# A change to a kernel

A Trainium2 kernel in Tile. Each change is traced through the code before it is run; then its result is given, and at the end why.

## The inputs

From the reference program:

~~~python
D_MODEL = 1024
BATCH = 1
SEQ = 512
DEPTH = 1
DEC_BATCH = 1
DEC_SEQ = 1024
PAST_LEN = 128
D_MIX = D_MODEL
D_ATTN = D_MIX // 2
D_POOL = D_MIX - D_ATTN
HEAD_DIM = 64
N_HEADS = D_ATTN // HEAD_DIM
N_KV_HEADS = 2
GROUP = N_HEADS // N_KV_HEADS
D_Q = N_HEADS * HEAD_DIM
D_KV = N_KV_HEADS * HEAD_DIM
POOL_WINDOWS = (2, 4, 8, 16)
N_POOL_GROUPS = len(POOL_WINDOWS)
POOL_GROUP_DIM = D_POOL // N_POOL_GROUPS
D_IN = D_Q + 2 * D_KV + D_POOL
D_FF = 4 * D_MODEL
GRID_W = 64
ROPE_THETA = 10000.0
Q_BLOCK = 128
EPS = 1e-6
N_MOD = 6
kernel_name = "hymba_attn_pool_encoder"
_first_inputs = setup_inputs
_drawn_inputs = setup_inputs
def setup_inputs(seed: int = 0) -> dict:
    key = jax.random.key(seed)
    ks = jax.random.split(key, 20)
    f32 = jnp.float32
    def nrm(k, shape, scale):
        return jax.random.normal(k, shape, f32) * scale
    def gain(k, shape):
        return 1.0 + 0.02 * jax.random.normal(k, shape, f32)
    return {
        "x_prompt": nrm(ks[0], (BATCH, SEQ, D_MODEL), 1.0),
        "x_sample": nrm(ks[1], (DEC_BATCH, DEC_SEQ, D_MODEL), 1.0),
        "c_prompt": nrm(ks[2], (BATCH, D_MODEL), 1.0),
        "c_sample": nrm(ks[3], (DEC_BATCH, D_MODEL), 1.0),
        "w_ada": nrm(ks[4], (DEPTH, D_MODEL, N_MOD * D_MODEL), 0.5 * D_MODEL ** -0.5),
        "b_ada": nrm(ks[5], (DEPTH, N_MOD * D_MODEL), 0.01),
        "g_pre_mix": gain(ks[6], (DEPTH, D_MODEL)),
        "g_post_mix": gain(ks[7], (DEPTH, D_MODEL)),
        "g_pre_mlp": gain(ks[8], (DEPTH, D_MODEL)),
        "g_post_mlp": gain(ks[9], (DEPTH, D_MODEL)),
        "w_in": nrm(ks[10], (DEPTH, D_MODEL, D_IN), D_MODEL ** -0.5),
        "g_q": gain(ks[11], (DEPTH, HEAD_DIM)),
        "g_k": gain(ks[12], (DEPTH, HEAD_DIM)),
        "w_pool": nrm(ks[13], (DEPTH, N_POOL_GROUPS, POOL_GROUP_DIM, POOL_GROUP_DIM), POOL_GROUP_DIM ** -0.5),
        "pool_scale": gain(ks[14], (DEPTH, D_POOL)),
        "w_out": nrm(ks[15], (DEPTH, D_MIX, D_MODEL), D_MIX ** -0.5),
        "w_ff1": nrm(ks[16], (DEPTH, D_MODEL, D_FF), D_MODEL ** -0.5),
        "w_ff2": nrm(ks[17], (DEPTH, D_FF, D_MODEL), D_FF ** -0.5),
    }
def setup_inputs(seed=0):
    import zlib
    import numpy as np
    out = dict(_first_inputs(seed))
    spreads = {}
    factors = {'b_ada': 3.901,
     'g_pre_mix': 8.0,
     'g_post_mix': 23.143,
     'g_pre_mlp': 98.729,
     'g_post_mlp': 105.773,
     'g_q': 118.64,
     'g_k': 121.396,
     'pool_scale': 68.161}
    for name, (base, spread) in spreads.items():
        noise = np.random.default_rng([zlib.crc32(name.encode()), seed]).standard_normal(out[name].shape)
        drawn = base * np.exp(spread * noise) if base else spread * noise
        out[name] = __import__('jax').numpy.asarray(drawn.astype(out[name].dtype))
    for name, factor in factors.items():
        out[name] = (out[name] * factor).astype(out[name].dtype)
    return out
def setup_inputs(seed=0):
    import zlib
    import numpy as np
    out = dict(_drawn_inputs(seed))
    spreads = {}
    factors = {'g_pre_mlp': 2.675, 'g_post_mlp': 2.771, 'g_q': 8.0, 'g_k': 8.0}
    for name, (base, spread) in spreads.items():
        noise = np.random.default_rng([zlib.crc32(name.encode()), seed]).standard_normal(out[name].shape)
        drawn = base * np.exp(spread * noise) if base else spread * noise
        out[name] = __import__('jax').numpy.asarray(drawn.astype(out[name].dtype))
    for name, factor in factors.items():
        out[name] = (out[name] * factor).astype(out[name].dtype)
    return out
~~~

## The kernel

This version passes the check below.

~~~python
from contextlib import ExitStack
import concourse.bass as bass
import concourse.tile as tile
from concourse import mybir
from concourse._compat import with_exitstack
F32 = mybir.dt.float32
F32R = mybir.dt.float32r
I32 = mybir.dt.int32
BF16 = mybir.dt.bfloat16
AF = mybir.ActivationFunctionType
AL = mybir.AluOpType
AX = mybir.AxisListType
PSUM = bass.MemoryType.PSUM
KB = 8
NFB = 32
EPS = 1e-6
MAGIC = float(0x5F3759DF)
V_GPM, V_GQM, V_GPL, V_GQL, V_PS, V_B, V_C = 0, 8, 16, 24, 32, 36, 84
NV = 100
def weave(fg, bgs):
    credit = [0.0] * len(bgs)
    for _ in fg:
        for i, (bg, rate) in enumerate(bgs):
            credit[i] += rate
            while credit[i] >= 1.0:
                credit[i] -= 1.0
                next(bg, None)
def drain(g):
    for _ in g:
        pass
def chain(*gs):
    for g in gs:
        yield from g
@with_exitstack
def hymba_encoder_layer(ctx, tc, xp, xs, ns_, vec, gqk, rope, edge, ident_in, w_ada_c,
                        w_in_k, w_in, w_pool, w_out, w_ff1, w_ff2, yp, ys):
    nc = tc.nc
    T = {0: 512, 1: 1024}
    NH = {0: 1, 1: 2}
    X = {0: xp, 1: xs}
    Y = {0: yp, 1: ys}
    def open_pool(name, bufs=1, **kw):
        g = tc.tile_pool(name=name, bufs=bufs, reuse_waits="tile", **kw)
        p = g.__enter__()
        return p, (lambda: g.__exit__(None, None, None))
    def open_each(prefix, n, **kw):
        ps = [open_pool(f"{prefix}{i}", **kw) for i in range(n)]
        def close():
            for _, c in reversed(ps):
                c()
        return [p for p, _ in ps], close
    const = ctx.enter_context(tc.tile_pool(name="const", bufs=1))
    rpool = ctx.enter_context(tc.tile_pool(name="rpool", bufs=2))
    st_p = ctx.enter_context(tc.tile_pool(name="stats", bufs=2))
    dram = ctx.enter_context(tc.tile_pool(name="dram", bufs=1, space=bass.MemoryType.DRAM))
    ps_mm = ctx.enter_context(tc.tile_pool(name="ps_mm", bufs=2, space=PSUM))
    ps_s = ctx.enter_context(tc.tile_pool(name="ps_s", bufs=1, space=PSUM))
    ps_t = ctx.enter_context(tc.tile_pool(name="ps_t", bufs=2, space=PSUM))
    ps_x = ctx.enter_context(tc.tile_pool(name="ps_x", bufs=1, space=PSUM))
    ps_m = ctx.enter_context(tc.tile_pool(name="ps_m", bufs=1, space=PSUM))
    q_d = {c: dram.tile([4, 64, 2, 2, T[c]], F32, name=f"q_d{c}") for c in (0, 1)}
    a_d = {c: dram.tile([4, 2, 2, 64, T[c]], F32, name=f"a_d{c}") for c in (0, 1)}
    p_d = {c: dram.tile([4, 128, T[c]], F32, name=f"p_d{c}") for c in (0, 1)}
    x1_d = {c: dram.tile([8, 128, T[c]], F32, name=f"x1_d{c}") for c in (0, 1)}
    dma = nc.sync.dma_start
    put = nc.scalar.dma_start
    vt = const.tile([128, NV], F32, name="vt")
    dma(vt, vec)
    ident = const.tile([128, 128], F32, name="ident")
    dma(ident, ident_in)
    ones = const.tile([128, 128], F32, name="ones")
    nc.vector.memset(ones, 1.0)
    mod = const.tile([128, 48, 2], F32, name="mod")
    a_mix = const.tile([128, KB, 2], F32, name="a_mix")
    a_mlp = const.tile([128, KB, 2], F32, name="a_mlp")
    gg_mix = const.tile([128, KB, 2], F32, name="gg_mix")
    gg_mlp = const.tile([128, KB, 2], F32, name="gg_mlp")
    edge_t = const.tile([128, 4, 2, 8], F32, name="edge_t")
    wp = const.tile([128, 4, 128], F32, name="wp")
    def bvec(off, n):
        return vt[:, off:off + n].unsqueeze(2).to_broadcast([128, n, 2])
    sc = const.tile([128, 2, KB], F32, name="sc")
    cvt = vt[:, V_C:V_C + 16].rearrange("p (c k) -> p c k", c=2)
    nc.scalar.activation(out=sc, in_=cvt, func=AF.Exp, scale=-1.0)
    nc.vector.tensor_scalar(sc, sc, 1.0, None, op0=AL.add)
    nc.vector.reciprocal(sc, sc)
    nc.vector.tensor_tensor(sc, sc, cvt, AL.mult)
    def load_raw(src, n=1024):
        r = rpool.tile([128, 1024], F32, tag="raw", name="raw")
        dma(r[:, :n], src)
        return r
    wp_ = [None]
    def load_w(src, n=1024, dst=None):
        r = load_raw(src, n)
        if dst is None:
            fh, fl = (wp_[0].tile([128, 1024], F32R, tag=t, name=t)[:, :n] for t in ("wh", "wl"))
        else:
            fh, fl = dst()
        nc.scalar.activation(out=fh, in_=r[:, :n], func=AF.Copy)
        nc.vector.tensor_tensor(fl, r[:, :n], fh.bitcast(F32), AL.subtract)
        return tuple(f.rearrange("p (k m) -> p k m", m=128) for f in (fh, fl))
    w_seq = []
    w_ready = []
    AHEAD = 2
    def next_w():
        while w_seq and len(w_ready) < AHEAD + 1:
            w_ready.append(load_w(*w_seq.pop(0)))
        return w_ready.pop(0)
    def mm_tile():
        return ps_mm.tile([128, 512], F32, tag="mm", name="mm")
    def block(ps, wh, wl, acts, ks=range(KB)):
        for i, k in enumerate(ks):
            ah, al = acts[k]
            nc.tensor.matmul(ps, lhsT=wh[:, k, :], rhs=ah, start=(i == 0), stop=False)
            nc.tensor.matmul(ps, lhsT=wh[:, k, :], rhs=al, start=False, stop=False)
            nc.tensor.matmul(ps, lhsT=wl[:, k, :], rhs=ah, start=False, stop=(i == len(ks) - 1))
            if i % 2 or i == len(ks) - 1:
                yield
    def rsqrt_small(out, ms, shape, pool, tag):
        t = pool.tile(shape, F32, tag=tag + "t", name="rs_t")
        nc.vector.tensor_scalar(out.bitcast(I32), ms.bitcast(I32), -0.5, MAGIC, op0=AL.mult, op1=AL.add)
        for _ in range(3):
            nc.vector.tensor_tensor(t, out, out, AL.mult)
            nc.vector.scalar_tensor_tensor(t, t, -0.5, ms, op0=AL.mult, op1=AL.mult)
            nc.vector.scalar_tensor_tensor(out, t, 1.5, out, op0=AL.add, op1=AL.mult)
    def norm_bc(ms, n=4):
        rs = st_p.tile([128, n], F32, tag="nv_rs", name="nv_rs")
        rsqrt_small(rs, ms, [128, n], st_p, "nv")
        r = ps_m.tile([128, n * 128], F32, tag="m", name="nv_r")
        for j in range(n):
            nc.tensor.matmul(r[:, j * 128:(j + 1) * 128], lhsT=rs[:, j:j + 1].to_broadcast([128, 128]),
                             rhs=ident, start=True, stop=True)
        rt = st_p.tile([128, n * 128], F32, tag="nv_R", name="nv_R")
        nc.scalar.activation(out=rt, in_=r, func=AF.Copy)
        return rt
    def square_sums(m, sq, first, last):
        n = m.shape[1]
        for j in range(n):
            nc.tensor.matmul(m[:, j, :], lhsT=sq[:, j * 128:(j + 1) * 128], rhs=ones[:, 0:m.shape[2]],
                             start=first and j == 0, stop=last and j == n - 1)
    def sums_tile(n=4):
        return ps_m.tile([128, n, 128], F32, tag="m", name="nv_m")
    def norm_sums(m):
        n = m.shape[1]
        ms = st_p.tile([128, n], F32, tag="nv_ms", name="nv_ms")
        nc.vector.tensor_scalar(ms, m[:, :, 0], 1.0 / 1024.0, EPS, op0=AL.mult, op1=AL.add)
        return norm_bc(ms, n)
    def norm_vec(sqs):
        m = sums_tile(sqs[0].shape[1] // 128)
        for i, sq in enumerate(sqs):
            square_sums(m, sq, i == 0, i == len(sqs) - 1)
        return norm_sums(m)
    def sumsq_add(ss, src, m, eng):
        sq = ss if m == 0 else st_p.tile([128, 512], F32, tag="sq", name="sq")[:, :src.shape[-1]]
        nc.scalar.activation(out=sq, in_=src, func=AF.Square)
        if 0 < m < KB - 1:
            eng.tensor_tensor(ss, ss, sq, AL.add)
        return sq
    def modulate(xt, R, a, sh, hh, hl):
        nc.vector.tensor_tensor(xt, xt, R, AL.mult)
        nc.scalar.activation(out=xt, in_=xt, func=AF.Identity, bias=sh, scale=a)
        nc.scalar.activation(out=hh, in_=xt, func=AF.Copy)
        nc.vector.tensor_tensor(hl, xt, hh.bitcast(F32), AL.subtract)
    def gemv_part(c, jb, r, cb, out):
        nc.vector.tensor_tensor_reduce(out=out, in0=r, in1=cb, op0=AL.mult, op1=AL.add,
                                       scale=1.0, scalar=0.0, accum_out=mod[:, jb, c:c + 1])
    def mod_mix(c, k):
        mc = mod[:, k:k + 9:8, c]
        nc.vector.tensor_tensor(mc, mc, vt[:, V_B + k:V_B + k + 9:8], AL.add)
        nc.vector.scalar_tensor_tensor(a_mix[:, k, c:c + 1], mod[:, 8 + k, c:c + 1], 1.0,
                                       vt[:, V_GPM + k:V_GPM + k + 1], op0=AL.add, op1=AL.mult)
    def gemv_cols(c, cb, lo=16, hi=48):
        for jb in range(lo, hi):
            r = load_raw(w_ada_c[jb])
            gemv_part(c, jb, r, cb, r)
            if jb % 8 == 7:
                j0 = jb - 7
                mc = mod[:, j0:j0 + 8, c]
                nc.vector.tensor_tensor(mc, mc, vt[:, V_B + j0:V_B + j0 + 8], AL.add)
                if j0 == 16:
                    nc.vector.tensor_tensor(gg_mix[:, :, c], mc, vt[:, V_GQM:V_GQM + 8], AL.mult)
                if j0 == 32:
                    nc.vector.scalar_tensor_tensor(a_mlp[:, :, c], mc, 1.0, vt[:, V_GPL:V_GPL + 8],
                                                   op0=AL.add, op1=AL.mult)
                if j0 == 40:
                    nc.vector.tensor_tensor(gg_mlp[:, :, c], mc, vt[:, V_GQL:V_GQL + 8], AL.mult)
            yield
    def make_cb(c, cb):
        for hf in range(2):
            m = ps_m.tile([128, 512], F32, tag="m", name="cbm")
            for k in range(4):
                kb = hf * 4 + k
                nc.tensor.matmul(m[:, k * 128:(k + 1) * 128],
                                 lhsT=sc[:, c, kb:kb + 1].to_broadcast([128, 128]), rhs=ident,
                                 start=True, stop=True)
            nc.scalar.activation(out=cb[:, hf * 512:(hf + 1) * 512], in_=m, func=AF.Copy)
    attc, attc_close = open_pool("attc", side="right")
    inp, inp_close = open_pool("inp", side="right")
    attp, attp_close = open_pool("attp", side="right")
    pq, pq_close = open_pool("pq", side="right")
    pa, pa_close = open_pool("pa")
    pb, pb_close = open_pool("pb")
    pc, pc_close = open_each("pc", 3)
    pd, pd_close = open_pool("pd")
    ac = {0: attp, 1: attc}
    vst = {c: ac[c].tile([128, T[c] // 128, 2, 2, 64], F32R, name=f"vst{c}") for c in (1, 0)}
    kst = {c: ac[c].tile([128, 2, T[c]], F32, name=f"kst{c}") for c in (1, 0)}
    cb0 = inp.tile([128, 1024], F32, name="cb0")
    tabs = inp.tile([128, 4, 8, 64], F32, name="tabs")
    def tmp(name, tag):
        return inp.tile([128, 512], F32, tag=tag, name=name, bufs=1 if tag == "ub" else 2)
    def setup_rest():
        dma(edge_t, edge)
        dma(wp.rearrange("p g d -> p (g d)"), w_pool)
        gt = tmp("gt", "y")
        dma(gt[:, 0:128], gqk.partition_broadcast(128))
        nc.vector.tensor_scalar(gt[:, 0:64], gt[:, 0:64], 0.125, None, op0=AL.mult)
        cst = tmp("cs", "t1")
        dma(cst, rope)
        cs = cst.rearrange("p (a b d) -> p a b d", a=2, b=8)
        def gb(lo):
            return gt[:, lo:lo + 32].unsqueeze(1).to_broadcast([128, 8, 32])
        for qk in range(2):
            o = 64 * qk
            nc.gpsimd.tensor_tensor(tabs[:, 2 * qk, :, 0:32], cs[:, 0], gb(o), AL.mult)
            nc.gpsimd.tensor_tensor(tabs[:, 2 * qk, :, 32:64], cs[:, 0], gb(o + 32), AL.mult)
            nc.gpsimd.tensor_scalar(tabs[:, 2 * qk + 1, :, 0:32], cs[:, 1], -1.0, None, op0=AL.mult)
            nc.gpsimd.tensor_tensor(tabs[:, 2 * qk + 1, :, 0:32], tabs[:, 2 * qk + 1, :, 0:32], gb(o + 32), AL.mult)
            nc.gpsimd.tensor_tensor(tabs[:, 2 * qk + 1, :, 32:64], cs[:, 1], gb(o), AL.mult)
    R_t = {}
    h_t = {}
    n_post = [0]
    s2 = ps_s.tile([128, 1024], F32, tag="s", name="s2")
    def pre_norm(hf):
        ms = st_p.tile([128, 4], F32, tag="pn_ms", name="pn_ms")
        for j in range(4):
            x = raw_tile()
            dma(x, ns_[hf * 4 + j])
            nc.scalar.activation(out=x, in_=x, func=AF.Square, accum_out=ms[:, j:j + 1])
            yield
        nc.vector.tensor_scalar(ms, ms, 1.0 / 1024.0, EPS, op0=AL.mult, op1=AL.add)
        R_t[1, hf] = norm_bc(ms)
        yield
    def raw_tile():
        return rpool.tile([128, 1024], F32, tag="raw", name="raw")
    def make_h(c, hf, pool):
        R = R_t[c, hf]
        for k in range(KB):
            hh = pool[k].tile([128, 512], F32R, name=f"hh{hf}_{k}")
            hl = pool[k].tile([128, 512], F32R, name=f"hl{hf}_{k}")
            if k % 2 == 0:
                x2 = raw_tile().rearrange("p (k t) -> p k t", k=2)
                dma(x2, X[c][k:k + 2, :, hf * 512:(hf + 1) * 512].rearrange("k p t -> p k t"))
            modulate(x2[:, k % 2], R, a_mix[:, k, c:c + 1], mod[:, k, c:c + 1], hh, hl)
            h_t[c, hf, k] = (hh, hl)
            yield
    def evac(ps, t=None):
        t = st_p.tile([128, 512], F32, tag="ss", name="xT") if t is None else t
        nc.scalar.activation(out=t, in_=ps, func=AF.Copy)
        return t
    def natural(xT, pool=None, tag="t", out=None):
        t = (pool or ps_t).tile([128, 512], F32, tag=tag, name="nat") if out is None else out
        for j in range(4):
            nc.tensor.transpose(t[:, j * 128:(j + 1) * 128], xT[:, j * 128:(j + 1) * 128], ident)
        return t
    def qk_post(c, hf, xT, blk):
        is_q = blk < 4
        n_post[0] += 1
        t = natural(xT, ps_m, "m") if n_post[0] % 2 else natural(xT, out=s2[:, 512:1024])
        yield
        sq = st_p.tile([128, 512], F32, tag="sq", name="sqh")
        nc.scalar.activation(out=sq, in_=t, func=AF.Square)
        ms = st_p.tile([128, 8], F32, tag="qms", name="qms")
        nc.vector.tensor_reduce(ms, sq.rearrange("p (g d) -> p g d", d=64), AX.X, AL.add)
        nc.vector.tensor_scalar(ms, ms, 1.0 / 64.0, EPS, op0=AL.mult, op1=AL.add)
        rs = st_p.tile([128, 8], F32, tag="qrs", name="qrs")
        rsqrt_small(rs, ms, [128, 8], st_p, "q")
        yield
        y = tmp("y", "y")
        nc.vector.tensor_tensor(y.rearrange("p (g d) -> p g d", d=64), t.rearrange("p (g d) -> p g d", d=64),
                                rs.unsqueeze(2).to_broadcast([128, 8, 64]), AL.mult)
        b0 = hf * 4
        tC = tabs[:, 0 if is_q else 2, b0:b0 + 4, :].unsqueeze(2).to_broadcast([128, 4, 2, 64])
        tS = tabs[:, 1 if is_q else 3, b0:b0 + 4, :].unsqueeze(2).to_broadcast([128, 4, 2, 64])
        t1, t2 = tmp("t1", "t1"), tmp("t2", "t2")
        y4, a4, b4 = (z.rearrange("p (j h d) -> p j h d", j=4, h=2) for z in (y, t1, t2))
        nc.vector.tensor_tensor(a4, y4, tC, AL.mult)
        nc.vector.tensor_tensor(b4[:, :, :, 0:32], y4[:, :, :, 32:64], tS[:, :, :, 0:32], AL.mult)
        nc.vector.tensor_tensor(b4[:, :, :, 32:64], y4[:, :, :, 0:32], tS[:, :, :, 32:64], AL.mult)
        nc.vector.tensor_tensor(t1, t1, t2, AL.add)
        yield
        tt = natural(t1)
        hl = inp.tile([128, 2, 512], F32R, tag="rh", name="rh", bufs=2)
        nc.scalar.activation(out=hl[:, 0], in_=tt, func=AF.Copy)
        nc.vector.tensor_tensor(hl[:, 1], tt, hl[:, 0].bitcast(F32), AL.subtract)
        sl = slice(hf * 512, (hf + 1) * 512)
        if is_q:
            for h in range(2):
                put(q_d[c][blk, :, h, :, sl], hl[h * 64:h * 64 + 64].bitcast(F32))
        else:
            for p in range(2):
                for h in range(2):
                    put(kst[c][p * 64:p * 64 + 64, h, sl], hl[h * 64:h * 64 + 64, p].bitcast(F32))
        yield
    def v_post(c, hf, xT):
        t = natural(xT)
        tv = t.rearrange("p (j h d) -> p j h d", j=4, h=2)
        vh = vst[c][:, hf * 4:hf * 4 + 4, :, 0, :]
        vl = vst[c][:, hf * 4:hf * 4 + 4, :, 1, :]
        nc.scalar.activation(out=vh, in_=tv, func=AF.Copy)
        nc.vector.tensor_tensor(vl, tv, vh.bitcast(F32), AL.subtract)
        yield
    u_t = {}
    def u_evac(c, hf, ps, g):
        n = T[c]
        if hf == 0:
            u = pq.tile([128, 8 + 512 + 8], F32, name=f"up{g}") if c == 0 else \
                inp.tile([128, 8 + 1024 + 8], F32, tag="u", name="u", bufs=1)
            nc.gpsimd.memset(u[:, 0:8], 0.0)
            nc.gpsimd.memset(u[:, 8 + n:16 + n], 0.0)
            u_t[c, g] = u
        nc.scalar.activation(out=u_t[c, g][:, 8 + hf * 512:8 + (hf + 1) * 512], in_=ps, func=AF.Copy)
    def u_post(c, g):
        u = u_t[c, g]
        w = 2 << g
        hw = w // 2
        for f in range(NH[c]):
            t0 = f * 512
            cur, off, width, step = u, 8 + t0 - hw, 512 + w - 1, 1
            for lv in range(g + 1):
                width -= step
                nx = inp.tile([128, 528], F32, tag=f"pl{lv % 2}", name="pl", bufs=1)
                (nc.gpsimd if c and lv == 0 else nc.vector).tensor_tensor(nx[:, :width], cur[:, off:off + width],
                                                              cur[:, off + step:off + step + width], AL.add)
                cur, off = nx, 0
                step *= 2
                yield
            mx = tmp("mx", "ub")
            uc = u[:, 8 + t0:8 + t0 + 512]
            nc.vector.scalar_tensor_tensor(mx, cur[:, :512], 1.0 / w, uc, op0=AL.mult, op1=AL.subtract)
            if f == 0:
                nc.vector.tensor_tensor(mx[:, 0:hw], cur[:, 0:hw], edge_t[:, g, 0, 0:hw], AL.mult)
                nc.vector.tensor_tensor(mx[:, 0:hw], mx[:, 0:hw], uc[:, 0:hw], AL.subtract)
            if f == NH[c] - 1 and hw > 1:
                e0 = 512 - (hw - 1)
                nc.vector.tensor_tensor(mx[:, e0:512], cur[:, e0:512], edge_t[:, g, 1, 0:hw - 1], AL.mult)
                nc.vector.tensor_tensor(mx[:, e0:512], mx[:, e0:512], uc[:, e0:512], AL.subtract)
            for _ in range(1 + 2 * c):
                yield
            pp = ps_m.tile([128, 512], F32, tag="m", name="pp")
            nc.tensor.matmul(pp, lhsT=wp[:, g, :], rhs=mx, start=True, stop=True)
            po = st_p.tile([128, 512], F32, tag="sq", name="po")
            nc.scalar.activation(out=po, in_=pp, func=AF.Copy, scale=vt[:, V_PS + g:V_PS + g + 1])
            put(p_d[c][g, :, t0:t0 + 512], po)
            yield
    STRIPES = (4, 5, 0, 1, 2, 3, 6, 7, 8, 9)
    def in_proj_p():
        pss = [mm_tile() for _ in range(2)]
        pss += [ps_t.tile([128, 512], F32, tag="t", name="tb") for _ in range(2)]
        pss += [s2[:, 0:512], s2[:, 512:1024], ps_x.tile([128, 512], F32, tag="x", name="xb")]
        hp = []
        ss = st_p.tile([128, 512], F32, tag="ss", name="ss")
        for k in range(KB):
            t = pd.tile([128, 512], F32, name=f"hp{k}")
            dma(t, xp[k])
            hp.append(t)
        for k in range(KB):
            if k == 0:
                nc.scalar.activation(out=ss, in_=hp[k], func=AF.Square)
            else:
                sq = st_p.tile([128, 512], F32, tag="sq", name="sq")
                nc.scalar.activation(out=sq, in_=hp[k], func=AF.Square)
                nc.vector.tensor_tensor(ss, ss, sq, AL.add)
        R = norm_vec([ss])
        make_cb(0, cb0)
        make_cb(1, cb1)
        for k in range(KB):
            g = []
            for jb in (k, 8 + k):
                r = pa.tile([128, 1024], F32, tag="ga", name="ga", bufs=5)
                dma(r, w_ada_c[jb])
                junk = inp.tile([128, 1024], BF16, tag="u", name="junk", bufs=1)
                gemv_part(0, jb, r, cb0, junk)
                g.append((jb, r))
            w = pb.tile([128, 7, 128], F32, name=f"pw{k}")
            dma(w.rearrange("p b m -> p (b m)"), w_in_k[k])
            mod_mix(0, k)
            nc.vector.tensor_tensor(hp[k], hp[k], R, AL.mult)
            nc.scalar.activation(out=hp[k], in_=hp[k], func=AF.Identity, bias=mod[:, k, 0:1], scale=a_mix[:, k, 0:1])
            for i in range(7):
                nc.tensor.matmul(pss[i], lhsT=w[:, i, :], rhs=hp[k], start=(k == 0), stop=(k == KB - 1))
                yield
            for jb, r in g:
                gemv_part(1, jb, r, cb1, r)
            mod_mix(1, k)
        xs_ = {}
        for i in (2, 3, 0, 4, 5, 1):
            xs_[STRIPES[i]] = evac(pss[i], pq.tile([128, 512], F32, name=f"xp{i}"))
        u_evac(0, 0, pss[6], 0)
        yield
        posts.append(qk_post(0, 0, xs_[4], 4))
        posts.append(qk_post(0, 0, xs_[0], 0))
        posts.append(v_post(0, 0, xs_[5]))
        posts.append(u_post(0, 0))
        rp = run_posts()
        for g in range(1, 4):
            w = pc[g - 1].tile([128, 8, 128], F32, name=f"pu{g}")
            dma(w, w_in[6 + g].rearrange("p k m -> p (k m)"))
            ps = mm_tile()
            for k in range(KB):
                nc.tensor.matmul(ps, lhsT=w[:, k, :], rhs=hp[k], start=(k == 0), stop=(k == KB - 1))
                if k % 2:
                    next(rp, None)
                yield
            u_evac(0, 0, ps, g)
            posts.append(u_post(0, g))
        for b in (1, 2, 3):
            posts.append(qk_post(0, 0, xs_[b], b))
        for _ in rp:
            yield
    S_IN = (4, 5, 9, 0, 8, 1, 7, 2, 6, 3)
    def in_proj_s():
        pend = []
        ws = {}
        for blk, hf in [(b, f) for f in range(2) for b in S_IN[:3]] + [(b, f) for b in S_IN[3:] for f in range(2)]:
            if hf == 0:
                ws[blk] = next_w()
            wh, wl = ws[blk]
            ps = mm_tile()
            for _ in block(ps, wh, wl, [h_t[1, hf, k] for k in range(KB)]):
                if pend and next(pend[0], 1) == 1:
                    pend.pop(0)
                yield
            if blk < 5:
                pend.append(qk_post(1, hf, evac(ps), blk))
            elif blk == 5:
                pend.append(v_post(1, hf, evac(ps)))
            else:
                u_evac(1, hf, ps, blk - 6)
                if hf == 1:
                    pend.append(u_post(1, blk - 6))
        while pend:
            drain(pend.pop(0))
            yield
    def attention(c, pool):
        n = T[c]
        nkb = n // 128
        ns = n // 512
        units = [(qb, j) for j in range(4) for qb in range(nkb)]
        state = {}
        def qk(u, h):
            qb, j = units[u]
            kv = j // 2
            if h == 0:
                qc = 1
                if qb % qc == 0:
                    q2 = pool.tile([128, 2, 2, qc * 128], F32, tag="q", name="q", bufs=2)
                    for dup in range(2):
                        dma(q2[dup * 64:dup * 64 + 64],
                                            q_d[c][j, :, :, :, qb * 128:(qb + qc) * 128])
                    state["q"] = q2
                q = state["q"][:, :, :, qb % qc * 128:qb % qc * 128 + 128].bitcast(F32R)
                ph = pool.tile([128, nkb, 2, 128], F32R, tag="ph", name="ph", bufs=2)
                pl = pool.tile([128, nkb, 2, 128], F32R, tag="pl", name="pl", bufs=2)
                state[u] = {"q": q, "ph": ph, "pl": pl}
            q = state[u]["q"]
            s = ps_s.tile([128, 1024], F32, tag="s", name="s") if c else s2
            for f in range(ns):
                for p in range(2):
                    nc.tensor.matmul(s[:, f * 512:(f + 1) * 512], lhsT=q[:, h, p, :],
                                     rhs=kst[c][:, kv, f * 512:(f + 1) * 512].bitcast(F32R),
                                     start=(p == 0), stop=(p == 1))
            mx = st_p.tile([128, 1], F32, tag="amx", name="amx", bufs=3)
            den = st_p.tile([128, 1], F32, tag="aden", name="aden", bufs=3)
            nc.vector.tensor_reduce(mx, s[:, :n], AX.X, AL.max, negate=True)
            pr = pool.tile([128, n], F32, tag="p", name="p", bufs=3)
            nc.scalar.activation(out=pr, in_=s[:, :n], func=AF.Exp, bias=mx, accum_out=den)
            nc.vector.reciprocal(den, den)
            nc.vector.tensor_scalar(pr, pr, den, None, op0=AL.mult)
            state[u][h] = pr
        def tr(u, h, f):
            pr = state[u][h]
            t = ps_t.tile([128, 4, 128], F32, tag="t", name="pT")
            for k in range(4):
                nc.tensor.transpose(t[:, k, :], pr[:, (4 * f + k) * 128:(4 * f + k + 1) * 128], ident)
            hi = state[u]["ph"][:, 4 * f:4 * f + 4, h, :]
            lo = state[u]["pl"][:, 4 * f:4 * f + 4, h, :]
            nc.scalar.activation(out=hi, in_=t, func=AF.Copy)
            nc.vector.tensor_tensor(lo, t, hi.bitcast(F32), AL.subtract)
        def pv(u):
            qb, j = units[u]
            kv = j // 2
            st = state.pop(u)
            x = ps_x.tile([128, 2, 128], F32, tag="x", name="x")
            for k in range(nkb):
                v = vst[c][:, k, kv].rearrange("p a d -> p (a d)")
                nc.tensor.matmul(x, lhsT=v, rhs=st["ph"][:, k], start=(k == 0), stop=False)
                nc.tensor.matmul(x, lhsT=v, rhs=st["pl"][:, k], start=False, stop=(k == nkb - 1))
                if k % 4 == 3:
                    yield
            ao = pool.tile([128, 2, 128], F32, tag="ao", name="ao", bufs=2)
            nc.scalar.activation(out=ao, in_=x, func=AF.Copy)
            put(a_d[c][j].rearrange("h p d t -> (p d) h t")[:, :, qb * 128:(qb + 1) * 128], ao)
        nu = len(units)
        for i in range(2 * nu + 3):
            if i < 2 * nu:
                qk(i // 2, i % 2)
                yield
            if 1 <= i <= 2 * nu:
                for f in range(ns):
                    tr((i - 1) // 2, (i - 1) % 2, f)
                    yield
            if i >= 3 and i % 2 == 1:
                yield from pv((i - 3) // 2)
    ss_t = {}
    acc = {}
    hb = {}
    ring = [[], 0]
    land_ = [None, 0]
    def land():
        return land_[0].tile([128, 512], F32, tag="x", name="x", bufs=land_[1])
    def pair():
        pools, n = ring
        ring[1] += 1
        n %= sum(b for _, b in pools)
        for i, (pool, b) in enumerate(pools):
            if n < b:
                return tuple(pool.tile([128, 512], F32R, tag=f"f{t}{i}", name=f"f{t}", bufs=b) for t in "hl")
            n -= b
    def hi_lo(c, hf):
        return [(t[:, 0], t[:, 1]) for t in hb[c, hf]]
    def out_proj(c, hf):
        sl = slice(hf * 512, (hf + 1) * 512)
        acts = {}
        for k in (4, 5, 6, 7, 0, 1, 2, 3):
            if k < 4:
                if k < 2:
                    r, r2 = acc[c, hf][2 * k:2 * k + 2]
                else:
                    t = raw_tile()
                    r, r2 = t[:, 0:512], t[:, 512:1024]
                for p, z in enumerate((r, r2)):
                    for h in range(2):
                        dma(z[h * 64:h * 64 + 64], a_d[c][k, h, p, :, sl])
                nc.gpsimd.tensor_tensor(r, r, r2, AL.add)
            else:
                r = acc[c, hf][k]
                dma(r, p_d[c][k - 4, :, sl])
            hh, hl = pair()
            nc.scalar.activation(out=hh, in_=r, func=AF.Copy)
            nc.vector.tensor_tensor(hl, r, hh.bitcast(F32), AL.subtract)
            acts[k] = (hh, hl)
        yield
        ss = st_p.tile([128, 512], F32, tag="ss", name="ss")
        for m in range(KB):
            wh, wl = next_w()
            ps = mm_tile()
            yield from block(ps, wh, wl, acts, ks=(4, 5, 6, 7, 0, 1, 2, 3))
            nc.scalar.activation(out=acc[c, hf][m], in_=ps, func=AF.Copy)
            sq = sumsq_add(ss, acc[c, hf][m], m, nc.gpsimd)
        ss_t[c, hf] = ss, sq
    def out_post(c, hf):
        sl = slice(hf * 512, (hf + 1) * 512)
        R = norm_vec(ss_t[c, hf])
        yield
        sqs = []
        if c == 0:
            sums = sums_tile()
        else:
            ss = st_p.tile([128, 512], F32, tag="ss", name="ss2")
        for m in range(KB):
            mx = acc[c, hf][m]
            xt = land()
            dma(xt, X[c][m, :, sl])
            nc.vector.scalar_tensor_tensor(mx, mx, gg_mix[:, m, c:c + 1], R, op0=AL.mult, op1=AL.mult)
            (nc.gpsimd if m % 2 and c == 0 else nc.vector).tensor_tensor(mx, mx, xt, AL.add)
            put(x1_d[c][m, :, sl], mx)
            if c == 0:
                nc.scalar.activation(out=xt, in_=mx, func=AF.Square)
                sqs.append(xt)
                if m > 1:
                    square_sums(sums, sqs[m - 2], m == 2, False)
            else:
                sq = sumsq_add(ss, mx, m, nc.gpsimd)
            yield
        if c == 0:
            for m in (KB - 2, KB - 1):
                square_sums(sums, sqs[m], False, m == KB - 1)
            R2 = norm_sums(sums)
        else:
            R2 = norm_vec([ss, sq])
        yield
        for m, (hh, hl) in enumerate(hi_lo(c, hf)):
            modulate(acc[c, hf][m], R2, a_mlp[:, m, c:c + 1], mod[:, 24 + m, c:c + 1], hh, hl)
            yield
    def ffn_ops(c, groups, split):
        allh = [(hf, 0, 512) for hf in range(NH[c])]
        ops = []
        g0 = done = 0
        def ff1(fb, hfs):
            ops.append(((w_ff1[fb],), fb, None, hfs))
        for gi, G in enumerate(groups):
            first, last = gi == 0, gi == len(groups) - 1
            if first and split:
                for h in allh:
                    for fb in range(G):
                        ff1(fb, [h])
                done = G
            while done < min(g0 + G + 1, NFB):
                ff1(done, allh)
                done += 1
            if last and split:
                for h in allh[:-1] + [(NH[c] - 1, 0, 256), (NH[c] - 1, 256, 256)]:
                    for m in range(KB):
                        w = None
                        if h[0] == 0:
                            w = (w_ff2[m, :, g0:g0 + G, :], G * 128) + \
                                ((lambda m=m: tuple(hb[c, 0][m][:, i, :G * 128] for i in range(2)),) if m > 2 else ())
                        ops.append((w, None, (m, g0, G, first, last), [h]))
            else:
                for m in range(KB):
                    ops.append(((w_ff2[m, :, g0:g0 + G, :], G * 128), None, (m, g0, G, first, last), allh))
            g0 += G
        return ops
    def ffn(c, pool, ops, fin, last_group):
        f_t = {}
        kept = {}
        for w, fb, cols, hfs in ops:
            if w is None:
                wh, wl = kept[cols[0]]
            else:
                wh, wl = next_w()
            for hf, t0, n in hfs:
                ps = mm_tile()[:, :n]
                if fb is not None:
                    yield from block(ps, wh, wl, hi_lo(c, hf))
                    r = land() if c == 0 else pool.tile([128, 512], F32, tag="r", name="r", bufs=2)
                    fh, fl = pair()
                    nc.scalar.activation(out=r, in_=ps, func=AF.Relu)
                    nc.scalar.activation(out=fh, in_=r, func=AF.Square)
                    nc.gpsimd.tensor_tensor(r, r, r, AL.mult)
                    nc.vector.tensor_tensor(fl, r, fh.bitcast(F32), AL.subtract)
                    f_t[fb, hf] = (fh, fl)
                    continue
                m, g0, G, first, last = cols
                if last and (m, hf) == (0, 0):
                    last_group()
                sl = slice(t0, t0 + n)
                a = acc[c, hf][m][:, sl]
                yield from block(ps, wh, wl, [tuple(f[:, sl] for f in f_t[g0 + i, hf]) for i in range(G)], range(G))
                if first:
                    nc.scalar.activation(out=a, in_=ps, func=AF.Copy)
                else:
                    nc.vector.tensor_tensor(a, a, ps, AL.add)
                if last:
                    kept[m] = wh, wl
                    if m == 0 and t0 == 0:
                        ss_t[c, hf] = st_p.tile([128, 512], F32, tag="ss", name="ssf")
                    ss = ss_t[c, hf][:, sl]
                    sq = sumsq_add(ss, a, m, nc.vector)
                    if m == KB - 1:
                        fin((c, hf, [ss, sq], t0, n))
    def finish(c, hf, sqs, t0=0, n=512, lands=4):
        sl = slice(hf * 512 + t0, hf * 512 + t0 + n)
        g = 512 // n
        steps = range(0, KB, g)
        xts = {}
        def load(m):
            xts[m] = land()
            dma(xts[m].rearrange("p (m t) -> p m t", m=g), x1_d[c][m:m + g, :, sl].rearrange("m p t -> p m t"))
        for m in steps[:lands]:
            load(m)
        R = norm_vec(sqs)
        yield
        for m in steps:
            if m not in xts:
                load(m)
            for i in range(g):
                a = acc[c, hf][m + i][:, t0:t0 + n]
                xt = xts[m][:, i * n:i * n + n]
                out = a if g == 1 else xt
                gg = gg_mlp[:, m + i, c:c + 1]
                if (m + i) % (2 if g == 1 else 3) == 1:
                    nc.scalar.activation(out=a, in_=a, func=AF.Copy, scale=gg)
                    nc.gpsimd.tensor_tensor(a, a, R, AL.mult)
                    nc.gpsimd.tensor_tensor(out, a, xt, AL.add)
                else:
                    nc.vector.scalar_tensor_tensor(a, a, gg, R, op0=AL.mult, op1=AL.mult)
                    nc.vector.tensor_tensor(out, a, xt, AL.add)
                yield
                yield
            dma(Y[c][m:m + g, :, sl].rearrange("m p t -> p m t"),
                (a if g == 1 else xts[m]).rearrange("p (m t) -> p m t", m=g))
    posts = []
    def run_posts():
        while posts:
            for _ in posts.pop(0):
                yield
    cb1 = pa.tile([128, 1024], F32, name="cb1")
    ip = in_proj_p()
    for _ in range(20):
        next(ip)
    setup_rest()
    weave(ip, [(chain(pre_norm(0), pre_norm(1)), 0.32)])
    for z in (pd_close, pc_close, pb_close, pa_close):
        z()
    pq_close()
    wpool = ctx.enter_context(tc.tile_pool(name="wpool", bufs=3, reuse_waits="tile"))
    wp_[0] = wpool
    hs0, hs0_close = open_each("hs0", KB)
    hs1, hs1_close = open_each("hs1", KB)
    drain(make_h(1, 0, hs0))
    w_seq += [(w_in[b],) for b in S_IN]
    w_seq += [(w_out[m],) for m in range(KB)]
    p_ops = ffn_ops(0, [7, 7, 6, 6, 6], False)
    w_seq += [op[0] for op in p_ops]
    w_seq += [(w_out[m],) for _ in range(2) for m in range(KB)]
    s_ops = ffn_ops(1, [5, 5, 5, 5, 4, 4, 4], True)
    w_seq += [op[0] for op in s_ops if op[0]]
    for _ in range(3):
        w_ready.append(load_w(*w_seq.pop(0)))
    drain(make_h(1, 1, hs1))
    att0, att0_close = open_pool("att0", side="right")
    bg = attention(0, att0)
    gv = gemv_cols(0, cb0, 16, 40)
    weave(in_proj_s(), [(bg, 1.35), (gv, 0.2)])
    drain(bg)
    drain(gv)
    att0_close()
    attp_close()
    inp_close()
    hs1_close()
    hs0_close()
    def hb_tiles(pools, name):
        return [p.tile([128, 2, 512], F32R, name=f"{name}{i}") for i, p in enumerate(pools)]
    def acc_tiles(pools, name):
        return [p.tile([128, 512], F32, name=f"{name}{i}") for i, p in enumerate(pools)]
    ea, ea_close = open_each("ea", KB)
    eb, eb_close = open_each("eb", KB)
    hb[0, 0] = hb[1, 1] = hb_tiles(ea, "hA")
    acc[0, 0] = acc[1, 1] = acc_tiles(eb, "accA")
    f0, f0_close = open_pool("f0")
    ring[:] = [(f0, 8)], 0
    land_[:] = f0, 4
    att1, att1_close = open_pool("att1", side="right")
    bg = attention(1, att1)
    cb = f0.tile([128, 1024], F32, name="cb")
    weave(out_proj(0, 0), [(bg, 0.5)])
    def gemv_rest():
        make_cb(0, cb)
        yield from gemv_cols(0, cb, 40)
        make_cb(1, cb)
        yield from gemv_cols(1, cb)
    gv = gemv_rest()
    fin = []
    weave(out_post(0, 0), [(bg, 1.5)])
    weave(ffn(0, f0, p_ops, fin.append, lambda: None), [(bg, 1.0), (gv, 0.2)])
    drain(bg)
    drain(gv)
    att1_close()
    attc_close()
    f0_close()
    fa, fa_close = open_pool("fa", side="right")
    ed, ed_close = open_each("ed", KB, side="right")
    fb, fb_close = open_pool("fb", side="right")
    ec, ec_close = open_each("ec", KB)
    f1, f1_close = open_pool("f1")
    hb[1, 0] = hb_tiles(ec, "hB")
    acc[1, 0] = acc_tiles(ed, "accB")
    ring[:] = [(fa, 8), (fb, 4)], 0
    land_[:] = f1, 4
    weave(out_proj(1, 0), [(finish(*fin.pop()), 0.7)])
    weave(out_proj(1, 1), [(out_post(1, 0), 0.7)])
    op = out_post(1, 1)
    fin = []
    right = [fb_close]
    def last_group():
        right.pop()()
        fx, fx_close = open_pool("fx", side="right")
        right.append(fx_close)
        land_[:] = fx, 8
    def finished(a):
        fin.append(finish(*a, lands=8))
    for _ in chain(ffn(1, f1, s_ops, finished, last_group), [0]):
        next(op, None)
        if fin and next(fin[0], 1) == 1:
            fin.pop(0)
    drain(op)
    for f in fin:
        drain(f)
    for z in (f1_close, ec_close, right[0], ed_close, fa_close, eb_close, ea_close):
        z()
_ORDER = ["xp", "xs", "ns_", "vec", "gqk", "rope", "edge", "ident", "w_ada_c", "w_in_k", "w_in", "w_pool",
          "w_out", "w_ff1", "w_ff2"]
def _layout(i):
    import numpy as np
    def a(name):
        return np.asarray(i[name])
    def cols(v):
        return v.reshape(-1, 128).T
    def xt(v):
        return v[0].T.reshape(8, 128, -1)
    def stat(w):
        k, m = w.shape
        return w.reshape(k // 128, 128, m // 128, 128).transpose(2, 1, 0, 3)
    w_ada = a("w_ada")[0]
    w_in = a("w_in")[0]
    rows = (np.arange(1024) // 64).astype(np.float32)
    colp = (np.arange(1024) % 64).astype(np.float32)
    inv = (np.float32(1.0) / (np.float32(10000.0) ** (np.arange(16, dtype=np.float32) / np.float32(16)))).astype(np.float32)
    ang = np.concatenate([rows[:, None] * inv, colp[:, None] * inv], axis=1).astype(np.float32)
    rope = np.stack([np.cos(ang), np.sin(ang)]).astype(np.float32).reshape(2, 8, 128, 32).transpose(2, 0, 1, 3)
    edge = np.ones((128, 4, 2, 8), np.float32)
    for g in range(4):
        hw = 1 << g
        for t in range(hw):
            edge[:, g, 0, t] = np.float32(1.0) / np.float32(t + hw)
        for t in range(hw - 1):
            edge[:, g, 1, t] = np.float32(1.0) / np.float32(2 * hw - 1 - t)
    out = {
        "xp": xt(a("x_prompt")), "xs": xt(a("x_sample")),
        "ns_": a("x_sample")[0].reshape(8, 128, 1024),
        "vec": np.concatenate([cols(a(n)[0]) for n in ("g_pre_mix", "g_post_mix", "g_pre_mlp", "g_post_mlp",
                                                       "pool_scale", "b_ada", )]
                              + [cols(a("c_prompt")[0]), cols(a("c_sample")[0])], axis=1),
        "gqk": np.concatenate([a("g_q")[0], a("g_k")[0]]).reshape(1, 128)[0],
        "rope": rope.reshape(128, 512), "edge": edge, "ident": np.eye(128, dtype=np.float32),
        "w_ada_c": w_ada.T.reshape(48, 128, 1024),
        "w_in_k": w_in[:, np.concatenate([np.arange(128) + 128 * b for b in (4, 5, 0, 1, 2, 3, 6)])]
        .reshape(8, 128, 896),
        "w_in": stat(w_in), "w_pool": a("w_pool")[0].transpose(1, 0, 2).reshape(128, 512),
        "w_out": stat(a("w_out")[0]), "w_ff1": stat(a("w_ff1")[0]), "w_ff2": stat(a("w_ff2")[0]),
    }
    return {k: np.ascontiguousarray(v) for k, v in out.items()}
def kernel(**inputs):
    import numpy as np
    import concourse.bacc as bacc
    from concourse.bass_utils import run_bass_kernel_spmd
    arrs = _layout(inputs)
    nc = bacc.Bacc("TRN2", target_bir_lowering=False, num_devices=1)
    feed, args = {}, []
    for n in _ORDER:
        feed[f"in_{n}"] = arrs[n]
        args.append(nc.dram_tensor(f"in_{n}", arrs[n].shape, mybir.dt.from_np(arrs[n].dtype), kind="ExternalInput").ap())
    for n, t in (("yp", 512), ("ys", 1024)):
        args.append(nc.dram_tensor(f"out_{n}", (8, 128, t), F32, kind="ExternalOutput").ap())
    with tile.TileContext(nc) as tc:
        hymba_encoder_layer(tc, *args)
    r = run_bass_kernel_spmd(nc, [feed], core_ids=[0])
    res = r.results[0]
    return tuple(np.ascontiguousarray(res[f"out_{n}"].reshape(1024, t).T[None])
                 for n, t in (("yp", 512), ("ys", 1024)))
~~~

## The check

Each version is built for the chip and then run in the instruction-level simulator with its race detector on. The run must end, and the outputs must be finite and agree with the reference within bounds. A version can fail by a data race, a semaphore race, a deadlock, NaN or inf, wrong values, a read of memory that it has not written, or a refusal by the build. The simulator fills memory that was never written with NaN and refuses most reads of bytes that still belong to an earlier tile. Tile gives a tile its slot at its first write; tiles of one tag take their slots in the order in which the code first writes them, while other ready work may be reordered; a deadlock over slots is found when the kernel is built.

## Change 1, to the kernel above

~~~diff
--- before.py
+++ after.py
@@ -420,7 +420,7 @@
             yield
     S_IN = (4, 5, 9, 0, 8, 1, 7, 2, 6, 3)
     def in_proj_s():
-        pend = []
+        pend, pend_u = [], []
         ws = {}
         for blk, hf in [(b, f) for f in range(2) for b in S_IN[:3]] + [(b, f) for b in S_IN[3:] for f in range(2)]:
             if hf == 0:
@@ -428,8 +428,9 @@
             wh, wl = ws[blk]
             ps = mm_tile()
             for _ in block(ps, wh, wl, [h_t[1, hf, k] for k in range(KB)]):
-                if pend and next(pend[0], 1) == 1:
-                    pend.pop(0)
+                for q in (pend, pend_u):
+                    if q and next(q[0], 1) == 1:
+                        q.pop(0)
                 yield
             if blk < 5:
                 pend.append(qk_post(1, hf, evac(ps), blk))
@@ -438,9 +439,11 @@
             else:
                 u_evac(1, hf, ps, blk - 6)
                 if hf == 1:
-                    pend.append(u_post(1, blk - 6))
-        while pend:
-            drain(pend.pop(0))
+                    pend_u.append(u_post(1, blk - 6))
+        while pend or pend_u:
+            for q in (pend, pend_u):
+                if q and next(q[0], 1) == 1:
+                    q.pop(0)
             yield
     def attention(c, pool):
         n = T[c]
~~~

### Trace

1. The diff by hunk.
   - Hunk 1: `pend = []` becomes `pend, pend_u = [], []`. Only Python lists change.
   - Hunk 2: at every yield of `block`, each of the two lists gets one `next`, `pend` first and `pend_u` second. This alters the code order of `qk_post`/`v_post` instructions against `u_post` instructions.
   - Hunk 3: `u_post(1, blk - 6)` goes to `pend_u`, and the final loop steps both lists in turn instead of draining one generator at a time.
   - Tags shared by the two kinds of post: `ps_m` tag "m" (1 slot), as `t` in odd `qk_post` calls and `pp` in `u_post`; and `st_p` tag "sq" (2 slots), as `sqh` and `po`. Tag "u" of `inp` (1 slot) is shared between successive `u_evac` calls. Of the two kinds of post, only `u_post` uses "pl0", "pl1" and "ub", and only `qk_post` uses "y", "t1", "t2" and "rh".

2. Clock of the loop. `block` with KB=8 yields at i=1,3,5,7, so every block gives 4 ticks. The blocks run (4,0),(5,0),(9,0),(4,1),(5,1),(9,1),(0,0),(0,1),(8,0),(8,1),(1,0),(1,1),(7,0),(7,1),(2,0),(2,1),(6,0),(6,1),(3,0),(3,1). That is ticks 1 to 80, and the final loop supplies ticks 81 onward. A post is appended after its block's fourth tick.

3. Calls per post. `qk_post` has 4 yields plus one exhausting call, 5 in all; call 1 writes `t`, call 2 writes `sqh`, call 3 is the last read of `t`. `v_post` takes 2. In `u_post` with c=1, each half has g+1 level yields, 3 idle yields from `range(1 + 2 * c)`, and 1 after `put`, so g+5 per half. `pp` and `po` are emitted at call g+5 and at call 2(g+5).

4. Does the new rate break the single "u" slot? The post for g=3 is appended after tick 24, and call n falls at tick 24+n. Its last read of `u` is at call 13, tick 37, while the next `u_evac` (block (8,0)) emits its `memset` after tick 36. The new tile's first write therefore precedes an old read in code order. The memset must wait for the slot, but the old read needs only "pl", "ub" and an earlier `pp` (call 8, tick 32), none of which depends on the new `u`. Other ready work may pass the waiting memset, so this closes. For g=2 the last read is call 11 at tick 52, before the next `u_evac`; for g=1 it is call 9 at tick 65, also before. Both close.

5. Which `qk_post` uses "m"? The line is `t = natural(xT, ps_m, "m") if n_post[0] % 2 else natural(xT, out=s2[:, 512:1024])`. `in_proj_p` runs five of them (blocks 4,0,1,2,3), so the counter stands at 5. In `in_proj_s` the ten posts number 6 to 15. The odd ones are the 2nd, 4th, 6th, 8th and 10th.

6. Suspicion: can `pp` and `po` be emitted between call 1 and call 2 of an odd `qk_post`? The first part of the cycle is then:
   - `t` holds the only "m" slot, so `pp` waits for the readers of `t`;
   - one reader of `t` is `nc.scalar.activation(out=sq, in_=t, func=AF.Square)`, which is the first write of `sqh`;
   - `po` is an earlier "sq" tile in code order, so `sqh` must wait until `po` has been first written;
   - `po` reads `pp`.

   That closes a ring. The ring needs the exact interleaving, so the ticks are run by hand.

7. Ticks of `pend`:
   - 1st `qk_post` at 5-9, `v_post` at 10-11.
   - 2nd at 17-21 (odd), `v_post` at 22-23.
   - 3rd at 29-33, 4th at 34-38 (odd).
   - 5th at 45-49, 6th at 50-54 (odd).
   - 7th at 61-65, 8th at 66-70 (odd).
   - 9th is appended after tick 76 and runs at 77-81; its exhausting call at 81 is in the final loop.
   - 10th (odd, counter 15) has call 1 at tick 82 and call 2 at tick 83.

8. Ticks of `pend_u`:
   - g=3: calls start at 25; `pp` at 32 and 40; exhausted at 41.
   - g=2: appended after 40, starts at 42; 7 per half; `pp` at 48 and 55; exhausted at 56.
   - g=1: starts at 57; 6 per half; `pp` at 62 and 68; exhausted at 69.
   - g=0: appended after 72, starts at 73; 5 per half; `pp` at call 5, tick 77, and at call 10, tick 82.

9. Comparison with odd call-1 ticks 17, 34, 50, 66 and 82. Ticks 17, 34, 50 and 66 have no `pp`. At 68 the 8th post's call 3 comes first in the tick because `pend` is stepped first, so `t` is already fully read in code order and `pp` simply waits for it; that one closes. Tick 82 is a hit: the 10th `qk_post` (block 3, hf 1) writes `t` into "m", then within the same `for q in (pend, pend_u)` pass the g=0 post emits `pp` in "m" and `po` in "sq". Only at tick 83 does the code reach `sqh`.

10. Recheck of the hit. For g=0, call 1 is the one level, calls 2-4 are the idle yields (mx is emitted at call 2), call 5 is the first `pp`; calls 6, 7-9 and 10 repeat it for f=1, and `NH[1]` is 2. Start at 73 puts call 10 at 82. For `pend`, the 9th post's calls 1-4 use ticks 77-80 and its fifth call at 81 returns 1, so it is popped; the 10th starts at 82. Both counts agree.

11. Can anything open the ring? "sq" has two slots, but the second slot does not help, since tiles of one tag are first written in code order and `po` stands ahead of `sqh`. "m" has `bufs=1`. `t` is not released before `sqh` and the later `y` multiply have read it. Reordering of other ready work cannot move `sqh` ahead of `po`. The old FIFO finished each post before the next began, so no `po` ever stood between `t` and `sqh`.

12. Remaining places. Operands and engines are unchanged, and no space is added. `q_d`, `kst`, `vst` and `p_d` writes keep their tiles, and their readers come after `in_proj_s`, so Tile's tracking still orders them. Nothing there outranks step 9.

13. Weighing. The ring at tick 82 follows from the trip counts and the per-tag write order, and does not depend on timing. It is a cycle over slots, which is found while the kernel is built, ahead of any value being computed. The forecast is a deadlock: `t` in "m" → `sqh` → `po` → `pp` → "m".

Verdict before the run: it deadlocks (chance of passing: 5 in 100).

### Result

The version deadlocked.

~~~text
DeadlockException: Deadlock detected!
Tile pp_2959 (needed by I-2960, InstMatmult from kernel.py::351) is waiting for a slot of tag 'm' of pool 'ps_m' (bufs=1); all of that tag's slots are held by nat_2954.
Tile x_3742 (needed by I-3743, InstDMACopy from kernel.py::577) is waiting for a slot of tag 'x' (without tag= or offset=, a tile's tag is its name) of pool 'f0' (bufs=4); all of that tag's slots are held by x_3652, x_3674, x_3688, x_3725.
Tile wh_4114 (needed by I-4116, InstActivation from kernel.py::99) is waiting for a slot of tag 'wh' (without tag= or offset=, a tile's tag is its name) of pool 'wpool' (bufs=3); all of that tag's slots are held by wh_3501, wh_3563, wh_4034.
Tile raw_4200 (needed by I-4201, InstDMACopy from kernel.py::90) is waiting for a slot of tag 'raw' (without tag= or offset=, a tile's tag is its name) of pool 'rpool' (bufs=2); all of that tag's slots are held by raw_4112, raw_4149.
If the tiles on a line above must be live at the same time, raise bufs= for their tag or give some of them another tag.
  line 850, in kernel: with tile.TileContext(nc) as tc:
~~~

## Trying a fix

Steps 9 and 11 found this fault: `pp_2959` is the `pp` of tick 82, and `nat_2954` is the `t` holding the only "m" slot. A repair must write `sqh` before any `po` can intervene; moving one yield does so without taking space.

~~~diff
--- before.py
+++ after.py
@@ -268,7 +268,7 @@
         n_post[0] += 1
         t = natural(xT, ps_m, "m") if n_post[0] % 2 else natural(xT, out=s2[:, 512:1024])
-        yield
         sq = st_p.tile([128, 512], F32, tag="sq", name="sqh")
         nc.scalar.activation(out=sq, in_=t, func=AF.Square)
+        yield
         ms = st_p.tile([128, 8], F32, tag="qms", name="qms")
         nc.vector.tensor_reduce(ms, sq.rearrange("p (g d) -> p g d", d=64), AX.X, AL.add)
~~~

`t` and `sqh` now come from one call, so at tick 82 `sqh` precedes `po` in "sq". `pp` then waits only for the square and the `y` multiply, neither of which needs `pp` or `po`. Call counts, tile sizes and operands stay the same, and the two lists keep advancing together. The remaining risk is a later cycle hidden by this one, chiefly through "u" or `s2`; the recounted ticks show none. Chance of passing: 92 in 100.

The patched version passed the check.

The run confirms that writing `sqh` in the call that writes `t` opens the ring; the patched version was not run on a chip. "A repair must write `sqh` before any `po` can intervene" is too strong: a separate tag for `po` would also open the ring. The patch cures the fault for the check. It keeps both lists stepping together and gives up only the yield between `t` and its square. The code shows no other place to mend.

## Why change 1 failed

The deciding rule comes from the statement of Tile under "The check": tiles of one tag are first written in code order. A second slot in "sq" therefore cannot let a later tile pass an earlier one that still waits for its data. The "sq" leg of the ring is read from the code, and the `x`, `wh` and `raw` lines are likely work stalled behind it.

In the first kernel one FIFO `pend` finished each post before the next began, so no `po` stood between `t` and `sqh`.

On a chip. The build stops while the instructions are being ordered, so no program exists and nothing reaches a chip.

The trace in hindsight. Step 9 decided it, on the rule set out in step 6: of the five odd posts, only the one whose first call is at tick 82 has a `pp` between its `t` and its `sqh`. Step 10's recount holds.

The result answers step 11's question whether anything opens the ring: nothing does. Step 4's closing of the "u" slot is supported too: the message lists no wait on "u", and the patched version keeps the same interleaving of `u_post` reads with the next `u_evac`, since the patch changes neither `u_post` nor the ticks at which `pend_u` is stepped.

To carry over. When generators that ran one after another are stepped in turn, list every tag they share and look for two tags in which the generators' tiles come in opposite order. Here both generators take "m" and then "sq", but across the yield `t` comes before `pp` in "m" while `po` comes before `sqh` in "sq"; `po` depends on `pp`, and `t` is held until `sqh` is written. Count calls to the last trips, since here only the final post met it.
